# A change to a kernel

A Trainium2 kernel in raw Bass. Each change is traced through the code before it is run; then its result is given, and at the end why.

## The inputs

From the reference program:

~~~python
D_MODEL = 1024
BATCH = 1
SEQ = 256
DEPTH = 2
N_CONV_LAYERS = DEPTH // 2
N_MLA_LAYERS = DEPTH - N_CONV_LAYERS
CONV_WIDTH = 3
V_HEAD_DIM = 128
N_HEADS = D_MODEL // V_HEAD_DIM
QK_NOPE_DIM = 128
QK_ROPE_DIM = 64
KV_LORA_RANK = D_MODEL // 4
Q_LORA_RANK = 3 * D_MODEL // 8
D_FF = -(-8 * D_MODEL // (3 * 256)) * 256
ROPE_THETA = 10000.0
RMS_EPS = 1e-6
Q_BLOCK = 128
DEPTH_2 = 1
CHUNK = 64
LEFT_CHUNKS = 8
A_HEADS = 8
A_HEAD_DIM = 64
A_WIDTH = A_HEADS * A_HEAD_DIM
REL_CLIP = 128
B_HEADS = 4
B_HEAD_DIM = 128
B_WIDTH = B_HEADS * B_HEAD_DIM
CONV_K = 4
PEER_HEADS = 8
N_KEYS = 128
N_EXPERTS = N_KEYS * N_KEYS
PEER_TOPK = 16
D_KEY = 256
PEER_BLOCK = 128
EPS = 1e-6
IN_SIZES = [A_WIDTH, A_WIDTH, A_WIDTH, 2 * B_WIDTH, B_WIDTH, B_WIDTH, B_HEADS, B_HEADS, D_MODEL, D_MODEL]
IN_COLS = sum(IN_SIZES)
_drawn_inputs = setup_inputs
def setup_inputs(seed=0):
    out = dict(first_inputs(seed))
    for name, value in second_inputs(seed + 1).items():
        if name != "x":
            out[name + "_2"] = value
    return out
def setup_inputs(seed=0):
    import zlib
    import numpy as np
    out = dict(_drawn_inputs(seed))
    spreads = {}
    factors = {'conv_ffn_norm_g': 5.12,
     'kv_norm_g': 8.0,
     'kv_latent_norm_g': 8.0,
     'mla_norm_g': 8.0,
     'mla_q_norm_g': 8.0,
     'mla_ffn_norm_g': 5.635,
     'b_ada_2': 3.042,
     'norm1_g_2': 8.0,
     'conv_b_2': 200.0,
     'b_igate_2': 64.0,
     'rel_bias_2': 8.0,
     'mlstm_norm_g_2': 29.341,
     'norm2_g_2': 21.28,
     'final_g_2': 21.281}
    for name, (base, spread) in spreads.items():
        noise = np.random.default_rng([zlib.crc32(name.encode()), seed]).standard_normal(out[name].shape)
        drawn = base * np.exp(spread * noise) if base else spread * noise
        out[name] = __import__('jax').numpy.asarray(drawn.astype(out[name].dtype))
    for name, factor in factors.items():
        out[name] = (out[name] * factor).astype(out[name].dtype)
    return out
~~~

## The kernel

This version passes the check below. Parts that the changes do not touch are left out, as marked.

~~~python
from contextlib import ExitStack
import numpy as np
import concourse.bass as bass
from concourse import mybir
ALU = mybir.AluOpType
ACT = mybir.ActivationFunctionType
F32 = mybir.dt.float32
F32R = mybir.dt.float32r
U32 = mybir.dt.uint32
I32 = mybir.dt.int32
AX = mybir.AxisListType.X
P = 128
T = 256
TB = T // P
D = 1024
DC = D // P
FF = 2816
FT = FF // P
HEADS = 8
# ... lines 20 to 24 left out
CW = 3
CK = 4
AH, AHD = 8, 64
BH, BD = 4, 128
CHUNK, CLIP = 64, 128
PH, NK, TOPK = 8, 128, 16
NEG = -1e30
LOWEST = -3e38
ROUND = 12582912.0
TWO_PI_PARTS = (6.28125, 1.935303211212158203125e-3, 3.9683743166540886e-09)
PI_BELOW = 3.1415925
# ... lines 36 to 42 stand in the diff
for _name, _count in STAGES:
    FIRST[_name] = BLOCKS
# ... lines 45 to 53 stand in the diff
                      ("final", DC), ("norm1", DC), ("norm2", DC), ("final2", DC), ("mlstm", BH), ("c", DC),
                      ("b_ada", 6 * DC), ("conv_w", CW * DC), ("conv2_w", CK * 2 * BH), ("conv2_b", 2 * BH),
                      ("inv_freq", 1)]:
    GAIN[_name] = GAINS
    GAINS += _count
def block_no(const, trip=None, per_trip=1):
    return (const, trip, per_trip)
def number(block):
    const, trip, per_trip = block
    return const if trip is None else const + trip * (RING * per_trip)
def lap(block):
    const, trip, per_trip = block
    return const // RING if trip is None else const // RING + trip * per_trip
def after(block, k):
    return (block[0] + k,) + block[1:]
def wait(eng, sem, value):
# ... lines 70 to 75 stand in the diff
PUT_OFF = NK - RING
KEPT = [126, 127, 125]
EXP_AFTER = 66
CONST = {}
CONSTS = 0
for _name, _count in [("ones", P), ("ident", P), ("iota", P), ("mask", 3 * P), ("upto", P), ("past0", P + 1),
# ... lines 82 to 84 left out
def build(nc, stream, ada, gains, consts, positions, x_in, band_bias, gate_bias, sub_keys, out, put_off):
    with ExitStack() as ctx:
        place = [(nc.sbuf_base + 63) // 64 * 64]
        def sem(name):
            return ctx.enter_context(nc.semaphore(name))
        def sb(name, shape, dt=F32):
            t = nc.alloc_sbuf_tensor_at(name, shape, dt, offset=place[0])
            place[0] += (int(np.prod(shape[1:])) * 4 + 31) // 32 * 32
            assert place[0] <= nc.sbuf_usable_end, (name, place[0])
            return t
        def apart():
            place[0] += (place_of_w + 192 - place[0]) % 512
# ... lines 97 to 99 left out
        wh = sb("wh", [P, RING, 1024], F32R)
        wl = sb("wl", [P, RING, 1024], F32R)
        apart()
        xh = sb("xh", [P, DC, T], F32R)
        xl = sb("xl", [P, DC, T], F32R)
        gv = sb("gv", [P, GAINS])
        mod = sb("mod", [P, 6 * DC])
        modg = sb("modg", [P, 2, DC])
# ... lines 108 to 113 left out
        sd = sb("sd", [P, T])
        rs = sb("rs", [P, T])
# ... lines 116 to 122 left out
        place[0] = peer_at
        hot = sb("hot", [P, 2, 2, 4, P])
        place[0] = cst_at + CONST["mask"][0] * 4
        acts = sb("acts", [P, RING, T])
        assert place[0] <= cst_at + CONSTS * 4
        place[0] = max(arena, peer_at + 8 * P * 4 * 2)
        gates = sb("gates", [P, T, NK])
        place[0] = arena
# ... lines 131 to 133 left out
        sq = sb("sq", [P, DC, T])
        ada_acc = sb("ada_acc", [P, 6, D])
        ada_w = sb("ada_w", [P, 2, D])
        shared = place[0]
        place[0] = arena + 2 * 8192
# ... lines 139 to 142 left out
        place[0] = shared
# ... lines 144 to 163 left out
        place[0] = shared
# ... lines 165 to 179 left out
        st = sb("st", [P, 3 * P])
        hb = sb("hb", [P, TB, BH, BD])
        ms = sb("ms", [P, 10, 2 * BH])
        place[0] = arena + 3 * 8192
        bias = sb("bias", [P, AH, 3 * P])
# ... lines 185 to 191 stand in the diff
        idx = sb("idx", [P, 2 * PH, TOPK], U32)
        idxf = sb("idxf", [P, 2 * PH, TOPK])
        cand = sb("cand", [P, PH, TOPK * TOPK])
        c2 = sb("c2", [P, TOPK * TOPK])
        best = sb("best", [P, TB, PH, TOPK])
        pick = sb("pick", [P, 3, PH, TOPK], U32)
        pickf = sb("pickf", [P, 2, PH, TOPK])
        eq = sb("eq", [P, PH, TOPK, TOPK])
# ... lines 200 to 205 stand in the diff
            return acc[:, j // 2, (j % 2) * T:(j % 2 + 1) * T]
        raw_in = [sem(f"raw_in{i}") for i in range(RING)]
        hi_ready = sem("hi_ready")
        lo_ready = sem("lo_ready")
        block_used = sem("block_used")
# ... lines 211 to 217 left out
        rooted = sem("rooted")
        scaled = sem("scaled")
        normed_hi = sem("normed_hi")
        normed = sem("normed")
# ... lines 222 to 227 left out
        res_add = sem("res_add")
        out_pair = sem("out_pair")
# ... lines 230 to 249 left out
        mixed_lo = sem("mixed_lo")
# ... lines 251 to 280 left out
        m_normed = sem("m_normed")
        m_turned = sem("m_turned")
        m_gated = sem("m_gated")
        m_hi = sem("m_hi")
        m_lo = sem("m_lo")
# ... lines 286 to 291 stand in the diff
        best_sub = sem("best_sub")
        best_exp = sem("best_exp")
        keys_ready = sem("keys_ready")
        keys_turned = sem("keys_turned")
        i_ready = sem("i_ready")
# ... lines 297 to 321 left out
        def normed_before(name):
            return sum(n * k for _, n, k in NORMS[:NORM_NO[name]])
        added = {name: i * DC for i, name in enumerate(["conv_out", "ffn1", "attn_out", "ffn2", "mix_out", "peer"])}
# ... lines 325 to 327 left out
        def _(sp):
# ... lines 329 to 340 left out
            sp.wait_ge(scaled, scaled_before("final2") + DC)
            sp.dma_start(out, sq[:]).then_inc(out_sent, 16)
            sp.wait_ge(out_sent, 16)
        @block.gpsimd
        def _(pool):
            pool.wait_ge(csilu_ready, 1)
            for n in range(6 * DC):
                part, k = divmod(n, DC)
                wait(pool, ada_added, n - 1)
                pool.dma_start(ada_w[:, n % 2], ada[k * P:(k + 1) * P, part * D:(part + 1) * D]).then_inc(ada_in[n % 2], 16)
            pool.wait_ge(mod_summed, 6)
            pool.dma_start(bias[:], band_bias).then_inc(band_in, 16)
# ... lines 353 to 367 left out
        def _(pe):
            def three(out_ap, a_hi, a_lo, b_hi, b_lo, start, stop, skip=False):
                pe.matmul(out_ap, a_hi, b_hi, start=start, stop=False, skip_group_check=skip)
                pe.matmul(out_ap, a_hi, b_lo, start=False, stop=False, skip_group_check=skip)
                return pe.matmul(out_ap, a_lo, b_hi, start=False, stop=stop, skip_group_check=skip)
            def ready(blk):
# ... lines 374 to 396 stand in the diff
                ready(blk)
                for c in range(DC):
                    if first_wait is not None:
                        pe.wait_ge(normed, first_wait + c + 1)
                    for b in range(TB):
                        mm = three(wk[:, bank, b * P:b * P + n], ah[:, c, b * P:(b + 1) * P], al[:, c, b * P:(b + 1) * P],
                                   piece(wh, blk, c * P, c * P + n), piece(wl, blk, c * P, c * P + n),
                                   c == 0 and b == 0, c == DC - 1, skip=True)
                mm.then_inc(block_used, 1)
            def norm_sum(name, c):
                if c == 0:
                    wait(pe, rooted, NORM_NO[name])
                pe.wait_ge(squares, squares_before(name) + c + 1)
                n = NORMS[NORM_NO[name]][1]
# ... lines 411 to 413 left out
            def norm_sums(name, first=0):
                for c in range(first, NORMS[NORM_NO[name]][1]):
                    norm_sum(name, c)
            def conv_tile(c, blk, first):
                wait(pe, gate_copied, c)
# ... lines 419 to 422 left out
                wait(pe, gated, c)
                features(after(blk, 1), 1, xh, xl)
                wait(pe, conved, c)
# ... lines 426 to 429 left out
            def add_out(stage, ah, al, done, count, norm):
                for c in range(DC):
                    blk = block_no(FIRST[stage] + c)
                    if c == 0:
                        pe.wait_ge(done, count)
                    wait(pe, res_add, added[stage] + c - 2 if c >= RING else 0)
                    features(blk, blk[0] % RING, ah, al)
                    if c >= 2:
                        norm_sum(norm, c - 2)
                if norm not in LATE:
                    norm_sums(norm, DC - 2)
# ... lines 441 to 448 left out
            def ffn(stage, norm, turn, beside=None):
                first = FIRST[stage]
                base = turn * FT
                def w2(blk, j, start, stop):
                    ready(blk)
                    pe.wait_ge(hid_lo, base + j + 1)
                    for o in range(DC):
                        mm = three(acc_tile(o), piece(wh, blk, o * P, o * P + P), piece(wl, blk, o * P, o * P + P),
                                   hidh[:], hidl[:], start and o % 2 == 0, stop, skip=True)
                        if stop and o in (1, 3, 5):
                            mm.then_inc(out_pair, 1)
                    mm.then_inc(block_used, 1)
# ... lines 461 to 470 left out
                def triple(j, blk, start):
                    pe.wait_ge(gate_scaled, base + j)
                    features(blk, b0, xh, xl)
                    pe.wait_ge(up_scaled, base + j)
# ... lines 475 to 481 left out
            base = normed_before("mla")
# ... lines 483 to 485 left out
            for k in range(2, 7):
                blk = after(lat0, k)
                wait(pe, lat_read, k - 2)
# ... lines 489 to 495 left out
            pe.wait_ge(normed, normed_before("kvlat") + KC)
            for k in range(4):
# ... lines 498 to 500 left out
                wait(pe, ukv_read, k - 1)
# ... lines 502 to 515 left out
                mm.then_inc(block_used, 1)
# ... lines 517 to 519 left out
            def uq(k):
                blk = block_no(FIRST["uq"] + k)
                if k == 0:
                    pe.wait_ge(normed, normed_before("qlat") + QC)
# ... lines 524 to 531 left out
                mm.then_inc(block_used, 1)
            def latent_scores(i):
                pe.wait_ge(rotated, 1 + i // 4)
                pe.wait_ge(uq_read, i // 2 + 1)
                for b in range(TB):
                    n = (b + 1) * P
                    unit = TB * i + b
                    wait(pe, masked, unit - 1)
                    bank = wk[:, unit % 2, 0:n]
# ... lines 541 to 546 left out
            def latent_turn(i):
                wait(pe, pt_ready, i)
# ... lines 549 to 564 left out
            def out_of_head(i):
                blk = block_no(FIRST["attn_out"] + i)
                ready(blk)
                pe.wait_ge(mixed_lo, i + 1)
                stop = i == HEADS - 1
                for o in range(DC):
                    mm = three(acc_tile(o), piece(wh, blk, o * P, o * P + P), piece(wl, blk, o * P, o * P + P),
                               yh[:, i], yl[:, i], i == 0 and o % 2 == 0, stop, skip=True)
                    if stop and o in (1, 3, 5):
                        mm.then_inc(out_pair, 1)
                mm.then_inc(block_used, 1)
# ... lines 576 to 592 left out
            def band_attention(beside):
# ... lines 594 to 611 left out
                def mix(i):
# ... lines 613 to 615 left out
                    bank = 2 + (i // 2) % 2
                    wait(pe, mixed_lo, HEADS + i // 2 - 1 if i >= 4 else 0)
# ... lines 618 to 639 left out
            def proj(k):
                blk = block_no(FIRST["proj"] + k)
                bank = blk[0] % RING
                if 9 <= k < 17:
# ... lines 644 to 654 left out
                    mm.then_inc(block_used, 1)
# ... lines 656 to 688 left out
            for unit in range(TB * BH):
# ... lines 690 to 702 left out
                wait(pe, m_out, unit)
# ... lines 704 to 706 left out
            norm_sums("final")
            proj(29)
# ... lines 709 to 711 left out
                    mm = pe.transpose(acc[:, i, b * P:(b + 1) * P], hb[:, b, i], const("ident"))
                mm.then_inc(m_turned, 1)
            proj(30)
            pe.wait_ge(rooted, NORM_NO["final"] + 1)
            def two_more(i, half):
# ... lines 717 to 741 stand in the diff
                b, g = divmod(n, 4)
                wait(pe, key_read, n - 3)
                for j in range(4):
                    mm = pe.matmul(acc[:, g, j * P:(j + 1) * P], qp[:, 4 * g + j, b * P:(b + 1) * P], sk[:, 4 * g + j],
# ... lines 746 to 751 stand in the diff
                features(blk, k, xh, xl)
            for i in range(RING):
                early(i, i, block_no(p0 + i))
            with pe.Fori(1, CHOICE // RING) as t:
                for k in range(RING):
# ... lines 757 to 793 left out
            def experts_out(j, k, blk, start, stop):
# ... lines 795 to 799 left out
                mm.then_inc(block_used, 1)
# ... lines 801 to 811 left out
        def _(sc_e):
            def hi(blk):
                n = number(blk)
                sc_e.wait_ge(raw_in[blk[0] % RING], (lap(blk) + 1) * 16)
                wait(sc_e, block_used, n - (RING - 1))
                nc.scalar.activation(wh[:, blk[0] % RING], raw[:, blk[0] % RING], ACT.Copy).then_inc(hi_ready, 1)
            def ahead(blk):
                if blk[1] is None and blk[0] + LEAD >= BLOCKS:
                    return
                hi(after(blk, LEAD))
            def used(blk):
                sc_e.wait_ge(block_used, number(blk) + 1)
            def square(name, c, src, src_sem=None, src_base=0):
                if c == 0:
                    wait(sc_e, normed, normed_before(name))
                if src_sem is not None:
                    sc_e.wait_ge(src_sem, src_base + c + 1)
                if name == "mix":
                    sc_e.wait_ge(gs_ready, 1)
                    nc.scalar.activation(sq[:, c], src[:, c], ACT.Square, scale=gs[:, c:c + 1]).then_inc(squares, 1)
                else:
                    nc.scalar.activation(sq[:, c], src[:, c], ACT.Square).then_inc(squares, 1)
            def norm(name, src, src_sem=None, src_base=0, splits=(), first=0):
                n = NORMS[NORM_NO[name]][1]
                sc0 = scaled_before(name)
                nc.scalar.preload_act_table(ACT.Sqrt)
                for c in range(first, n):
                    square(name, c, src, src_sem, src_base)
                sc_e.wait_ge(summed, NORM_NO[name] + 1)
                eps = cols[:, 4:5] if name == "mix" else cols[:, 0:1]
                nc.scalar.activation(sd[:], norm_bank(name), ACT.Sqrt, bias=eps, scale=1.0 / (n * P)
                                     ).then_inc(rooted, 1)
                if name == "mix":
                    nc.scalar.preload_act_table(ACT.Silu)
                for s, (dst, off, b) in enumerate(splits):
                    for c in range(n):
                        sc_e.wait_ge(scaled, sc0 + s * n + c + 1)
                        if b is None:
                            ins = nc.scalar.activation(dst[:, off + c], sq[:, c], ACT.Copy)
                        else:
                            ins = nc.scalar.activation(dst[:, off + c], sq[:, c], ACT.Identity,
                                                       bias=mod[:, b * DC + c:b * DC + c + 1])
                        ins.then_inc(normed_hi, 1)
            def late_split(name, c, base):
                sc_e.wait_ge(res_add, base + c + 1)
                nc.scalar.activation(xh[:, c], h[:, c], ACT.Copy, scale=gain(name, c)).then_inc(normed_hi, 1)
                square(name, c, h, res_add, base)
            def late_root(name):
                sc_e.wait_ge(summed, NORM_NO[name] + 1)
                n = NORMS[NORM_NO[name]][1]
                nc.scalar.activation(sd[:], norm_bank(name), ACT.Sqrt, bias=cols[:, 0:1], scale=1.0 / (n * P)
                                     ).then_inc(rooted, 1)
# ... lines 864 to 868 left out
            for c in range(DC):
                sc_e.wait_ge(x_landed[c // 4], 16)
                nc.scalar.activation(xh[:, c], h[:, c], ACT.Copy, scale=gain("conv", c)).then_inc(normed_hi, 1)
# ... lines 872 to 882 left out
            nc.scalar.activation(ang[:, 6], ang[:, 4], ACT.Sin, bias=cols[:, 1:2], scale=-1.0).then_inc(trig, 1)
            def conv_tile(c, blk):
# ... lines 885 to 889 left out
                nc.scalar.activation(dst, cv[:, 1], ACT.Copy).then_inc(conved_hi, 1)
# ... lines 891 to 893 left out
            def add_out(stage, norm_name):
                for c in range(DC):
                    ahead(block_no(FIRST[stage] + c))
                    if c >= 1:
                        if norm_name in LATE:
                            late_split(norm_name, c - 1, added[stage])
                        else:
                            square(norm_name, c - 1, h, res_add, added[stage])
                if norm_name in LATE:
                    late_split(norm_name, DC - 1, added[stage])
            add_out("conv_out", "ffn1")
            def ffn(stage, norm_name, turn):
                first = FIRST[stage]
                base = turn * FT
# ... lines 908 to 942 left out
            def mla_hi(c):
                nc.scalar.activation(yh[:, c], h[:, c], ACT.Copy, scale=gain("mla", c)).then_inc(normed_hi, 1)
# ... lines 945 to 949 left out
            nc.scalar.activation(gs[:], gsq[:], ACT.Sqrt).then_inc(gs_ready, 1)
# ... lines 951 to 964 left out
            for c in range(QC):
                sc_e.wait_ge(scaled, scaled_before("qlat") + c + 1)
                nc.scalar.activation(lath[:, KC + c], sq[:, c], ACT.Copy).then_inc(normed_hi, 1)
# ... lines 968 to 970 left out
            def exps(n, h0):
                for b in range(TB):
                    sc_e.wait_ge(masked, TB * n + b + 1)
                    wait(sc_e, turned, n)
                    s = TB * (n - h0) + b
                    nc.scalar.activation(pr[:, b, 0:(b + 1) * P], sc[:, b, 0:(b + 1) * P], ACT.Exp,
                                         bias=stat[:, 0, s:s + 1], accum_out=stat[:, 1, s:s + 1]).then_inc(expd, 1)
            def keep_turned(n, bank):
                sc_e.wait_ge(turned, n + 1)
                wait(sc_e, mixed, n - 1)
                nc.scalar.activation(pt[:, n % 2], bank, ACT.Copy).then_inc(pt_ready, 1)
# ... lines 982 to 992 left out
            for i in range(HEADS + 2):
# ... lines 994 to 999 left out
                if 1 <= i <= HEADS:
                    sc_e.wait_ge(mixed, i)
                    nc.scalar.activation(yh[:, i - 1], wk[:, 3, 0:T], ACT.Copy).then_inc(mixed_hi, 1)
            for c in range(DC):
                late_split("ffn2", c, added["attn_out"])
            def band_attention(beside):
                def keep_hi(j):
                    if j % 2 == 1:
                        sc_e.wait_ge(mixed, HEADS + j + 1)
                        nc.scalar.activation(yh[:, j // 2], acc[:, 2 + (j // 2) % 2, 0:T], ACT.Copy).then_inc(mixed_hi, 1)
# ... lines 1010 to 1021 left out
            def proj(k, load=True):
# ... lines 1023 to 1025 left out
                if k == 0:
                    used(blk)
                    nc.scalar.activation(sv[:], wk[:, blk[0] % RING, 0:T], ACT.Copy).then_inc(gate_kept, 1)
                elif k < 9:
# ... lines 1030 to 1033 left out
                    wait(sc_e, conv2, k - 2)
                    nc.scalar.activation(u[:, k % 2, CK - 1:], wk[:, blk[0] % RING, 0:T], ACT.Copy).then_inc(conv_kept, 1)
                    sc_e.wait_ge(conv_kept, k)
                    nc.scalar.activation(uc[:, CK * (k % 2)], u[:, k % 2, 0:T], ACT.Identity, scale=gv[:, w0:w0 + 1],
                                         bias=gain("conv2_b", c)).then_inc(tapped, 1)
# ... lines 1039 to 1045 left out
                if k in (12, 16):
                    dst = vb[:].rearrange("p b h d -> p b (h d)") if k == 12 else va[:].rearrange("p b h d -> p b (h d)")
                    nc.scalar.activation(dst, wk[:, 0:2], ACT.Copy).then_inc(proj_act, 1)
                elif k < 25:
                    dst = qa[:, k - 17] if k < 21 else ka[:, k - 21]
                    nc.scalar.activation(dst, src, ACT.Copy).then_inc(proj_act, 1)
                else:
                    dst = ob[:, k - 25] if k < 29 else (ga if k < 37 else gb)[:, (k - 29) % DC]
                    nc.scalar.activation(dst, src, ACT.Tanh, scale=0.5).then_inc(proj_act, 1)
                    sc_e.wait_ge(proj_act, k - 14)
                    nc.scalar.activation(dst, dst, ACT.Copy, scale=0.5, bias=0.5).then_inc(sigmoids, 1)
# ... lines 1057 to 1059 left out
            nc.scalar.activation(gw[:, :, 1], gw[:, :, 0], ACT.Exp, scale=-1.0).then_inc(gate_exp, 1)
            sc_e.wait_ge(gate_exp, 1)
            nc.scalar.activation(gw[:, :, 2], gw[:, :, 1], ACT.Ln, bias=cols[:, 3:4]).then_inc(gate_exp, 1)
# ... lines 1063 to 1071 left out
            for unit in range(TB * BH):
# ... lines 1073 to 1076 left out
                wait(sc_e, m_mixed, unit)
                nc.scalar.activation(st[:, 0:n], acc[:, 2, 0:n], ACT.Copy).then_inc(st_ready, 1)
# ... lines 1079 to 1084 left out
                if unit >= 4:
                    square("final", 2 * unit - 8, h)
                    square("final", 2 * unit - 7, h)
            ahead(block_no(FIRST["proj"] + 29))
            sc_e.wait_ge(m_sq, TB * BH)
            nc.scalar.activation(ms[:, 5], ms[:, 4], ACT.Sqrt, bias=cols[:, 0:1], scale=1.0 / BD).then_inc(m_root, 1)
            late_root("final")
            proj(29, load=False)
            proj(30)
            for i in range(BH):
                sc_e.wait_ge(m_gated, i + 1)
# ... lines 1096 to 1111 stand in the diff
                nc.scalar.activation(ks[:, b, 4 * g:4 * g + 4], acc[:, g].rearrange("p (s k) -> p s k", s=4), ACT.Copy
                                     ).then_inc(key_read, 1)
            p0 = FIRST["peer"]
            def activate(blk, i, k):
                used(blk)
                nc.scalar.activation(acts[:, k], wk[:, k, 0:T], ACT.Gelu_apprx_tanh).then_inc(act_ready, 1)
            def gate_group(g, par):
                sc_e.wait_ge(hot_used, g + 1)
                tok = gates[:, bass.ds(g * 4, 4)].rearrange("p t k -> p (t k)")
                nc.scalar.activation(tok, acc[:, 2 + par], ACT.Copy).then_inc(gates_kept, 1)
# ... lines 1122 to 1156 left out
            def weights_hi(j, k, blk):
# ... lines 1158 to 1160 left out
                nc.scalar.activation(ph[:, k], w32[:], ACT.Copy).then_inc(w_hi, 1)
# ... lines 1162 to 1177 left out
        def _(dve):
            v = nc.vector
            done = [0]
            def chain(ins):
                done[0] += 1
                ins.then_inc(step, 1)
                dve.wait_ge(step, done[0])
            def lo(blk):
                s = blk[0] % RING
                dve.wait_ge(hi_ready, number(blk) + 1)
                v.tensor_tensor(wl[:, s], raw[:, s], wh[:, s].bitcast(F32), ALU.subtract).then_inc(lo_ready, 1)
            def ahead(blk):
                if blk[1] is None and blk[0] + LEAD >= BLOCKS:
                    return
                lo(after(blk, LEAD))
            def used(blk):
                dve.wait_ge(block_used, number(blk) + 1)
            def norm(name, src, splits=(), dst=None):
                n = NORMS[NORM_NO[name]][1]
                sc0, hi0 = scaled_before(name), normed_before(name)
                dve.wait_ge(rooted, NORM_NO[name] + 1)
                wait(dve, scaled, sc0)
                wait(dve, normed, hi0)
                chain(v.reciprocal(rs[:], sd[:]))
                def scale(g, c, to):
                    v.scalar_tensor_tensor(out=to, in0=src[:, c], scalar=g(c), in1=rs[:], op0=ALU.mult,
                                           op1=ALU.mult).then_inc(scaled, 1)
                if dst is not None:
                    for c in range(n):
                        scale(dst[0], c, dst[1][:, c])
                    return
                for s, (g, th, tl, off, shift) in enumerate(splits):
                    def rest(c):
                        dve.wait_ge(normed_hi, hi0 + s * n + c + 1)
                        a, b = sq[:, c], th[:, off + c].bitcast(F32)
                        if shift is None:
                            ins = v.tensor_tensor(tl[:, off + c], a, b, ALU.subtract)
                        else:
                            ins = v.scalar_tensor_tensor(out=tl[:, off + c], in0=a, in1=b, op0=ALU.add, op1=ALU.subtract,
                                                         scalar=mod[:, shift * DC + c:shift * DC + c + 1])
                        ins.then_inc(normed, 1)
                    for c in range(n):
                        if s > 0:
                            dve.wait_ge(normed, hi0 + (s - 1) * n + c + 1)
                        scale(g, c, sq[:, c])
                        if c >= 1:
                            rest(c - 1)
                    rest(n - 1)
            def gain_of(name):
                return lambda c: gain(name, c)
            def columns(t, base=0):
                return lambda c: t[:, base + c:base + c + 1]
            def late_rest(name, c, by=None, to_hi=xh, to_lo=xl, off=0):
                dve.wait_ge(normed_hi, normed_before(name) + off + c + 1)
                v.scalar_tensor_tensor(out=to_lo[:, c], in0=h[:, c], scalar=gain(by or name, c), in1=to_hi[:, c].bitcast(F32),
                                       op0=ALU.mult, op1=ALU.subtract).then_inc(normed, 1)
            v.memset(cols[:, 0:1], EPS).then_inc(set_up, 1)
            v.memset(cols[:, 1:2], float(np.pi / 2)).then_inc(set_up, 1)
# ... lines 1236 to 1246 left out
            dve.wait_ge(rooted, NORM_NO["conv"] + 1)
# ... lines 1248 to 1259 left out
            def conv_tile(c, blk):
# ... lines 1261 to 1265 left out
                base = c * (CW + 1)
# ... lines 1267 to 1306 left out
            def add_out(stage, factor=None, beside=None, late=None):
                for c in range(DC):
                    blk = block_no(FIRST[stage] + c)
                    ahead(blk)
                    if beside:
                        beside(c)
                    used(blk)
                    src = wk[:, blk[0] % RING, 0:T]
                    if factor is None:
                        ins = v.tensor_tensor(h[:, c], h[:, c], src, ALU.add)
                    else:
                        ins = v.scalar_tensor_tensor(out=h[:, c], in0=src, scalar=factor(c), in1=h[:, c], op0=ALU.mult,
                                                     op1=ALU.add)
                    ins.then_inc(res_add, 1)
                    if late and c >= 1:
                        late_rest(late, c - 1)
                if late:
                    late_rest(late, DC - 1)
            add_out("conv_out", late="ffn1")
            def ffn(stage, norm_name, turn, pieces_of, late=None, beside=None):
                first = FIRST[stage]
                base = turn * FT
# ... lines 1329 to 1512 left out
            for c in range(DC):
                if c in (0, 2, 4):
                    dve.wait_ge(out_pair, 3 + c // 2 + 1)
                elif c == 6:
                    used(block_no(FIRST["attn_out"] + HEADS - 1))
                v.tensor_tensor(h[:, c], h[:, c], acc_tile(c), ALU.add).then_inc(res_add, 1)
# ... lines 1519 to 1521 left out
            def band_attention(beside):
# ... lines 1523 to 1528 left out
                for i in range(HEADS + 1):
# ... lines 1530 to 1536 left out
                    if j >= 1 and j % 2 == 1:
                        dve.wait_ge(mixed_hi, HEADS + j // 2 + 1)
                        v.tensor_tensor(yl[:, j // 2], acc[:, 2 + (j // 2) % 2, 0:T], yh[:, j // 2].bitcast(F32),
                                        ALU.subtract).then_inc(mixed_lo, 1)
# ... lines 1541 to 1550 left out
                chain(v.tensor_tensor(modg[:, 0], modg[:, 0], gv[:, GAIN["final"]:GAIN["final"] + DC], ALU.mult))
# ... lines 1552 to 1560 left out
            def proj(k):
                blk = block_no(FIRST["proj"] + k)
                ahead(blk)
                if k == 3:
                    dve.wait_ge(band_in, 48)
                    dve.wait_ge(gate_turned, 1)
                    for b in range(TB):
                        v.tensor_tensor(gt[:, b], acc[:, 0, b * P:b * P + 2 * BH], gbias[:], ALU.add).then_inc(gate_biased, 1)
                if 1 <= k < 9:
# ... lines 1570 to 1573 left out
                    for t in range(1, CK):
                        if t == CK - 1:
                            wait(dve, silu2, k - 1)
# ... lines 1577 to 1595 left out
            def m_decays(i):
                wait(dve, decay_sums, TB * i)
# ... lines 1598 to 1647 left out
            for i in range(BH):
                dve.wait_ge(m_turned, i + 1)
                wait(dve, m_lo, i - 1)
                wait(dve, m_hi, i - 1)
# ... lines 1652 to 1654 left out
                v.tensor_tensor(yl[:, 4 + i], uc[:, i % 2], yh[:, 4 + i].bitcast(F32), ALU.subtract).then_inc(m_lo, 1)
            dve.wait_ge(rooted, NORM_NO["final"] + 1)
            wait(dve, scaled, scaled_before("final"))
            chain(v.reciprocal(rs[:], sd[:]))
            def beside_band(i, half):
                if 31 + 2 * i + half < 45:
                    proj(31 + 2 * i + half)
                if half == 1:
                    v.scalar_tensor_tensor(out=h[:, i], in0=h[:, i], scalar=gain("final", i), in1=rs[:], op0=ALU.mult,
                                           op1=ALU.mult).then_inc(scaled, 1)
# ... lines 1665 to 1671 stand in the diff
                v.tensor_tensor(uc[:, 0], ga[:, k], wk[:, b, 0:T], ALU.mult).then_inc(step, 1)
                done[0] += 1
# ... lines 1674 to 1686 stand in the diff
                done[0] += 1
                chain(v.match_replace(spare, out_v[:, 0:8], values, LOWEST))
                chain(v.max(out_v[:, 8:16], spare))
                ins = v.max_index(out_i[:, 8:16], out_v[:, 8:16], spare)
                if last_sem is None:
# ... lines 1692 to 1695 left out
            def spread(ap, dims):
                for d in range(3):
                    if d not in dims:
                        ap = ap.unsqueeze(d + 1)
                return ap.to_broadcast([P, PH, TOPK, TOPK])
# ... lines 1701 to 1705 left out
            for b in range(TB):
# ... lines 1707 to 1722 left out
                v.tensor_tensor(best[:, b], best[:, b], soft[:, b, 0].unsqueeze(2).to_broadcast([P, PH, TOPK]),
                                ALU.subtract).then_inc(best_sub, 1)
# ... lines 1725 to 1775 left out
            def weigh(j, k, lap_no):
# ... lines 1777 to 1782 left out
                wait(dve, w_hi, j)
                wait(dve, w_lo, j)
                g = gates[:, :, bass.ds(key_1, 1)].rearrange("p t a -> p (t a)")
                v.tensor_tensor(w32[:], acts[:, k], g, ALU.mult).then_inc(w_ready, 1)
            def rest(j, k):
                dve.wait_ge(w_hi, j + 1)
                v.tensor_tensor(pl[:, k], w32[:], ph[:, k].bitcast(F32), ALU.subtract).then_inc(w_lo, 1)
# ... lines 1790 to 1805 left out
            for c in range(DC):
                v.scalar_tensor_tensor(out=h[:, c], in0=acc_tile(c), scalar=mod[:, 5 * DC + c:5 * DC + c + 1], in1=h[:, c],
                                       op0=ALU.mult, op1=ALU.add).then_inc(res_add, 1)
            norm("final2", h, dst=(gain_of("final2"), sq))
def pieces(w):
    k, n = w.shape
    return w.reshape(k // P, P, n // P, P).transpose(2, 1, 0, 3).reshape(n // P, P, (k // P) * P)
def padded(w, width):
    return np.concatenate([w, np.zeros(w.shape[:2] + (width - w.shape[2],), np.float32)], axis=2)
def kernel(x, positions, conv_norm_g, conv_w_in, conv_w, conv_w_out, conv_ffn_norm_g, conv_ffn_w13, conv_ffn_w2,
# ... lines 1816 to 1822 left out
    blocks = []
# ... lines 1824 to 1826 left out
    def ffn(w13, w2):
        gu = pieces(f(w13)[0]).reshape(2, FT, P, 1024)
        o = f(w2)[0].reshape(FT, P, D)
        order = [gu[0, 0], gu[1, 0]]
# ... lines 1831 to 1839 left out
    uq = np.concatenate([uq[:, :, NOPE:NOPE + half].reshape(QR, -1), uq[:, :, NOPE + half:].reshape(QR, -1),
                         uq[:, :, :NOPE].reshape(QR, -1)], axis=1)
    uq = pieces(uq).reshape(6, 2, P, QC * P).transpose(0, 2, 1, 3).reshape(6, P, 2 * QC * P)
    ukv = f(w_ukv).reshape(KC, P, HEADS, 2, NOPE)
    ukv = ukv.transpose(3, 2, 1, 0, 4).reshape(2, 2, 4, P, KC, NOPE)
    blocks.append(ukv.transpose(0, 1, 3, 4, 2, 5).reshape(4, P, 1024))
    blocks.append(padded(uq, 1024))
    blocks.append(f(mla_w_o)[0].reshape(HEADS, P, D))
    blocks.append(ffn(mla_ffn_w13, mla_ffn_w2))
    win = f(w_in_2)[0]
    sizes = [512, 512, 512, 1024, 512, 512, BH, BH, D, D]
    qa, ka, va, qkb, vb, ob, ib, fb, ga, gb = np.split(win, np.cumsum(sizes)[:-1], axis=1)
    gate = np.concatenate([ib, fb, np.zeros((D, P - 2 * BH), np.float32)], axis=1)
    blocks.append(pieces(np.concatenate([gate, qkb], axis=1)))
# ... lines 1854 to 1861 stand in the diff
    blocks += [pu, pv[KEPT], pv[:PUT_OFF]]
    stream = np.concatenate(blocks)
    del blocks, pu
    assert stream.shape == (BLOCKS, P, 1024)
    def column(a):
        return f(a).reshape(-1, P).T
    inv_freq = (np.float32(10000.0) ** (-np.arange(0, ROPE, 2, dtype=np.float32) / np.float32(ROPE))).astype(np.float32)
    gains = np.concatenate(
        [column(a) for a in (conv_norm_g, conv_ffn_norm_g, kv_norm_g, mla_norm_g, kv_latent_norm_g, mla_q_norm_g,
                             mla_ffn_norm_g, final_norm_g, norm1_g_2, norm2_g_2, final_g_2, mlstm_norm_g_2, c_2, b_ada_2)]
        + [f(conv_w)[0].reshape(CW, DC, P).transpose(2, 1, 0).reshape(P, -1),
           f(conv_w_2)[0].reshape(CK, 2 * BH, P).transpose(2, 1, 0).reshape(P, -1), column(conv_b_2),
           np.tile(inv_freq, 4)[:, None]], axis=1).astype(np.float32)
# ... lines 1875 to 1899 left out
~~~

## The check

Each version is built for the chip and then run in the instruction-level simulator with its race detector on. The run must end, and the outputs must be finite and agree with the reference within bounds. A version can fail by a data race, a semaphore race, a deadlock, NaN or inf, wrong values, a read of memory that it has not written, or a refusal by the build. The simulator fills memory that was never written with NaN and refuses most reads of bytes that still belong to an earlier tile.

## Change 1, to the kernel above

~~~diff
--- before.py
+++ after.py
@@ -36,7 +36,7 @@
 RING = 3
 LEAD = 2
 STAGES = [("conv_in", 3 * DC), ("conv_out", DC), ("ffn1", 3 * FT), ("latent", 7), ("ukv", 4), ("uq", 6),
-          ("attn_out", DC), ("ffn2", 3 * FT), ("proj", 45), ("branch", DC), ("mix_out", DC),
+          ("attn_out", DC), ("ffn2", 3 * FT), ("proj", 45), ("branch_mix", 2 * DC),
           ("peer_q", 2 * PH), ("peer", 2 * NK)]
 FIRST = {}
 BLOCKS = 0
@@ -45,9 +45,9 @@
     BLOCKS += _count
 MOD_BANK = (FIRST["ffn2"] + 2) % RING
 NORMS = [("conv", DC, 1), ("ffn1", DC, 1), ("mla", DC, 2), ("kvlat", KC, 1), ("qlat", QC, 1), ("ffn2", DC, 1),
-         ("mix", DC, 1), ("final", DC, 0), ("peer", DC, 1), ("final2", DC, 0)]
+         ("mix", DC, 1), ("final", DC, 0), ("peer", DC, 2), ("final2", DC, 0)]
 NORM_NO = {n: i for i, (n, _, _) in enumerate(NORMS)}
-LATE = ["conv", "ffn1", "mla", "ffn2"]
+LATE = ["conv", "ffn1", "mla", "ffn2", "peer"]
 GAIN = {}
 GAINS = 0
 for _name, _count in [("conv", DC), ("ffn1", DC), ("kv", DC), ("mla", DC), ("kvlat", KC), ("qlat", QC), ("ffn2", DC),
@@ -70,6 +70,10 @@
     if isinstance(value, int) and value <= 0:
         return
     eng.wait_ge(sem, value)
+def branch_block(k):
+    return block_no(FIRST["branch_mix"] + max(2 * k - 1, 0))
+def mix_block(k):
+    return block_no(FIRST["branch_mix"] + min(2 * k + 2, 2 * DC - 1))
 CHOICE = 77
 GATE_TRIPS = T // 16
 assert CHOICE + RING * GATE_TRIPS + RING == NK
@@ -185,7 +189,11 @@
         sk = sb("sk", [P, 2 * PH, NK])
         gbias = sb("gbias", [P, 2 * BH])
         place[0] = arena
-        qp = sb("qp", [P, 2 * PH, T])
+        apart()
+        gxh = sb("gxh", [P, DC, 384], F32R)
+        place[0] = shared
+        apart()
+        gxl = sb("gxl", [P, DC, 384], F32R)
         place[0] = shared
         s2 = sb("s2", [P, NK])
         val = sb("val", [P, 2 * PH, TOPK])
@@ -200,6 +208,9 @@
         key = sb("key", [P, TB, 3, PH, TOPK])
         soft = sb("soft", [P, TB, 2, PH])
         ks = sb("ks", [P, TB, 2 * PH, NK])
+        qp = sb("qp", [P, 2 * PH, T])
+        qtmp = sb("qtmp", [P, 2, T])
+        qcol = sb("qcol", [P, 2 * PH])
         wk = ctx.enter_context(nc.psum_tensor("wk", [P, 4, 512], F32))
         acc = ctx.enter_context(nc.psum_tensor("acc", [P, 4, 512], F32))
         def acc_tile(j):
@@ -286,6 +297,11 @@
         branch_sum = sem("branch_sum")
         branch_hi = sem("branch_hi")
         branch_lo = sem("branch_lo")
+        shift_hi = sem("shift_hi")
+        shift_lo = sem("shift_lo")
+        qp_scaled = sem("qp_scaled")
+        qcol_ready = sem("qcol_ready")
+        peer_scaled = sem("peer_scaled")
         qp_ready = sem("qp_ready")
         key_scored = sem("key_scored")
         key_read = sem("key_read")
@@ -374,23 +390,23 @@
                 pe.wait_ge(lo_ready, number(blk) + 1)
             def piece(w, blk, lo, hi):
                 return w[:, blk[0] % RING, lo:hi]
-            def features(blk, bank, ah, al, first_wait=None):
+            def features(blk, bank, ah, al, first_wait=None, n=T):
                 ready(blk)
                 for c in range(DC):
                     if first_wait is not None:
                         pe.wait_ge(normed, first_wait + c + 1)
-                    mm = three(wk[:, bank, 0:T], piece(wh, blk, c * P, c * P + P), piece(wl, blk, c * P, c * P + P),
-                               ah[:, c], al[:, c], c == 0, c == DC - 1)
+                    mm = three(wk[:, bank, 0:n], piece(wh, blk, c * P, c * P + P), piece(wl, blk, c * P, c * P + P),
+                               ah[:, c, 0:n], al[:, c, 0:n], c == 0, c == DC - 1)
                 mm.then_inc(block_used, 1)
-            def two_features(blk, banks, ah, al, first_wait):
+            def two_features(blk, banks, ah, al, first_wait, n=T):
                 ready(blk)
                 ready(after(blk, 1))
                 for c in range(DC):
                     pe.wait_ge(normed, first_wait + c + 1)
                     for k in range(2):
                         b = after(blk, k)
-                        mm = three(wk[:, banks[k], 0:T], piece(wh, b, c * P, c * P + P), piece(wl, b, c * P, c * P + P),
-                                   ah[:, c], al[:, c], c == 0, c == DC - 1)
+                        mm = three(wk[:, banks[k], 0:n], piece(wh, b, c * P, c * P + P), piece(wl, b, c * P, c * P + P),
+                                   ah[:, c, 0:n], al[:, c, 0:n], c == 0, c == DC - 1)
                         if c == DC - 1:
                             mm.then_inc(block_used, 1)
             def tokens(blk, bank, ah, al, n, first_wait=None):
@@ -717,25 +733,44 @@
                 if 31 + 2 * i + half < 45:
                     proj(31 + 2 * i + half)
             band_attention(two_more)
-            pe.wait_ge(mixed_lo, HEADS + AH // 2)
             pe.wait_ge(m_lo, BH)
             pe.wait_ge(proj_act, 30)
-            for k in range(DC):
-                blk = block_no(FIRST["branch"] + k)
+            def branch(k):
+                blk = branch_block(k)
                 ready(blk)
                 wait(pe, branch_sum, k - 1)
-                for s in range(2):
+                for s in (1, 0):
                     for c in range(4):
                         at = (4 * s + c) * P
+                        if k == 0 and s == 0:
+                            pe.wait_ge(mixed_lo, HEADS + c + 1)
                         mm = three(wk[:, 2 * (k % 2) + s, 0:T], piece(wh, blk, at, at + P), piece(wl, blk, at, at + P),
                                    yh[:, 4 * s + c], yl[:, 4 * s + c], c == 0, c == 3)
                 mm.then_inc(block_used, 1)
-            add_out("mix_out", xh, xl, branch_lo, DC, "peer")
-            base = normed_before("peer")
-            for k in range(2 * PH):
-                blk = block_no(FIRST["peer_q"] + k)
+            def mix_out(k):
+                blk = mix_block(k)
+                ready(blk)
+                pe.wait_ge(branch_lo, k + 1)
+                stop = k == DC - 1
+                for o in range(DC):
+                    mm = three(acc_tile(o), piece(wh, blk, o * P, o * P + P), piece(wl, blk, o * P, o * P + P),
+                               xh[:, k], xl[:, k], k == 0 and o % 2 == 0, stop, skip=True)
+                    if stop and o in (1, 3, 5):
+                        mm.then_inc(out_pair, 1)
+                mm.then_inc(block_used, 1)
+            branch(0)
+            for k in range(1, DC):
+                branch(k)
+                mix_out(k - 1)
+            mix_out(DC - 1)
+            q0 = block_no(FIRST["peer_q"])
+            pe.wait_ge(shift_lo, 1)
+            two_features(q0, [q0[0] % RING, (q0[0] + 1) % RING], gxh, gxl, normed_before("peer"), T + 2)
+            norm_sums("peer")
+            for k in range(2, 2 * PH):
+                blk = after(q0, k)
                 wait(pe, qp_ready, k - 2)
-                features(blk, blk[0] % RING, xh, xl, base if k == 0 else None)
+                features(blk, blk[0] % RING, gxh, gxl, n=T + 2)
             pe.wait_ge(qp_ready, 2 * PH)
             pe.wait_ge(band_in, 48)
             for n in range(4 * TB):
@@ -746,6 +781,7 @@
                                    start=True, stop=True)
                 mm.then_inc(key_scored, 1)
             p0 = FIRST["peer"]
+            pe.wait_ge(normed, normed_before("peer") + 2 * DC)
             def early(i, k, blk):
                 if not isinstance(i, int) or i >= RING:
                     pe.wait_ge(act_ready, i + (1 - RING))
@@ -1096,16 +1132,37 @@
                 nc.scalar.activation(yh[:, 4 + i], uc[:, i % 2], ACT.Copy).then_inc(m_hi, 1)
             band_attention(lambda i, half: proj(31 + 2 * i + half) if 31 + 2 * i + half < 45 else None)
             for k in range(DC):
-                ahead(block_no(FIRST["branch"] + k))
+                ahead(branch_block(k))
+                if k >= 1:
+                    ahead(mix_block(k - 1))
                 sc_e.wait_ge(branch_sum, k + 1)
                 nc.scalar.activation(xh[:, k], uc[:, 2], ACT.Copy).then_inc(branch_hi, 1)
-            add_out("mix_out", "peer")
-            norm("peer", h, res_add, 4 * DC, splits=[(xh, 0, 3)], first=DC - 1)
+            ahead(mix_block(DC - 1))
+            nc.scalar.preload_act_table(ACT.Sqrt)
+            sc_e.wait_ge(block_used, number(mix_block(DC - 2)) + 1)
+            nc.scalar.activation(gxh[:, :, T:T + 2], mod[:, 3 * DC:4 * DC].unsqueeze(2).to_broadcast([P, DC, 2]), ACT.Copy
+                                 ).then_inc(shift_hi, 1)
+            for c in range(DC):
+                sc_e.wait_ge(res_add, added["mix_out"] + c + 1)
+                nc.scalar.activation(gxh[:, c, 0:T], h[:, c], ACT.Copy, scale=modg[:, 1, c:c + 1]).then_inc(normed_hi, 1)
+                square("peer", c, h, res_add, added["mix_out"])
+            q0 = block_no(FIRST["peer_q"])
+            ahead(q0)
+            late_root("peer")
             for k in range(2 * PH):
-                blk = block_no(FIRST["peer_q"] + k)
-                ahead(blk)
+                blk = after(q0, k)
+                if k > 0:
+                    ahead(blk)
                 used(blk)
-                nc.scalar.activation(qp[:, k], wk[:, blk[0] % RING, 0:T], ACT.Copy).then_inc(qp_ready, 1)
+                nc.scalar.activation(qcol[:, k:k + 1], wk[:, blk[0] % RING, T:T + 1], ACT.Copy).then_inc(qcol_ready, 1)
+                if 6 <= k < 6 + DC:
+                    c = k - 6
+                    sc_e.wait_ge(peer_scaled, c + 1)
+                    nc.scalar.activation(xh[:, c], sq[:, c], ACT.Identity, bias=mod[:, 3 * DC + c:3 * DC + c + 1]
+                                         ).then_inc(normed_hi, 1)
+                sc_e.wait_ge(qp_scaled, k + 1)
+                sc_e.wait_ge(qcol_ready, k + 1)
+                nc.scalar.activation(qp[:, k], qtmp[:, k % 2], ACT.Identity, bias=qcol[:, k:k + 1]).then_inc(qp_ready, 1)
             for n in range(4 * TB):
                 b, g = divmod(n, 4)
                 sc_e.wait_ge(key_scored, n + 1)
@@ -1665,7 +1722,7 @@
             band_attention(beside_band)
             dve.wait_ge(sigmoids, 20)
             for k in range(DC):
-                blk = block_no(FIRST["branch"] + k)
+                blk = branch_block(k)
                 ahead(blk)
                 used(blk)
                 b = 2 * (k % 2)
@@ -1674,13 +1731,51 @@
                 chain(v.tensor_tensor(uc[:, 1], gb[:, k], wk[:, b + 1, 0:T], ALU.mult))
                 wait(dve, branch_lo, k)
                 v.tensor_tensor(uc[:, 2], uc[:, 0], uc[:, 1], ALU.add).then_inc(branch_sum, 1)
+                if k >= 1:
+                    ahead(mix_block(k - 1))
                 dve.wait_ge(branch_hi, k + 1)
                 v.tensor_tensor(xl[:, k], uc[:, 2], xh[:, k].bitcast(F32), ALU.subtract).then_inc(branch_lo, 1)
             dve.wait_ge(scaled, scaled_before("final") + DC)
-            add_out("mix_out", columns(mod, 2 * DC))
-            norm("peer", h, splits=[(columns(modg[:, 1]), xh, xl, 0, 3)])
+            ahead(mix_block(DC - 1))
+            dve.wait_ge(shift_hi, 1)
+            v.tensor_tensor(gxl[:, :, T:T + 2], mod[:, 3 * DC:4 * DC].unsqueeze(2).to_broadcast([P, DC, 2]),
+                            gxh[:, :, T:T + 2].bitcast(F32), ALU.subtract).then_inc(shift_lo, 1)
+            def peer_rest(c):
+                dve.wait_ge(normed_hi, normed_before("peer") + c + 1)
+                v.scalar_tensor_tensor(out=gxl[:, c, 0:T], in0=h[:, c], scalar=modg[:, 1, c:c + 1],
+                                       in1=gxh[:, c, 0:T].bitcast(F32), op0=ALU.mult, op1=ALU.subtract).then_inc(normed, 1)
+            for c in range(DC):
+                if c in (0, 2, 4):
+                    dve.wait_ge(out_pair, 9 + c // 2 + 1)
+                elif c == 6:
+                    used(mix_block(DC - 1))
+                v.scalar_tensor_tensor(out=h[:, c], in0=acc_tile(c), scalar=mod[:, 2 * DC + c:2 * DC + c + 1], in1=h[:, c],
+                                       op0=ALU.mult, op1=ALU.add).then_inc(res_add, 1)
+                if c >= 1:
+                    peer_rest(c - 1)
+            peer_rest(DC - 1)
+            q0 = block_no(FIRST["peer_q"])
+            ahead(q0)
+            dve.wait_ge(rooted, NORM_NO["peer"] + 1)
+            chain(v.reciprocal(rs[:], sd[:]))
+            def peer_scale(c):
+                v.scalar_tensor_tensor(out=sq[:, c], in0=h[:, c], scalar=modg[:, 1, c:c + 1], in1=rs[:], op0=ALU.mult,
+                                       op1=ALU.mult).then_inc(peer_scaled, 1)
+            def true_rest(c):
+                dve.wait_ge(normed_hi, normed_before("peer") + DC + c + 1)
+                v.scalar_tensor_tensor(out=xl[:, c], in0=sq[:, c], in1=xh[:, c].bitcast(F32), op0=ALU.add, op1=ALU.subtract,
+                                       scalar=mod[:, 3 * DC + c:3 * DC + c + 1]).then_inc(normed, 1)
             for k in range(2 * PH):
-                ahead(block_no(FIRST["peer_q"] + k))
+                blk = after(q0, k)
+                if k > 0:
+                    ahead(blk)
+                if 6 <= k < 6 + DC:
+                    peer_scale(k - 6)
+                used(blk)
+                wait(dve, qp_ready, k - 1)
+                v.tensor_tensor(qtmp[:, k % 2], rs[:], wk[:, blk[0] % RING, 0:T], ALU.mult).then_inc(qp_scaled, 1)
+                if 6 <= k < 6 + DC:
+                    true_rest(k - 6)
             def top16(values, spare, out_v, out_i, last_sem=None):
                 chain(v.max(out_v[:, 0:8], values))
                 v.max_index(out_i[:, 0:8], out_v[:, 0:8], values).then_inc(step, 1)
@@ -1854,8 +1949,12 @@
     for v in (vb, va):
         blocks.append(v.reshape(4, 2, P, 512).transpose(0, 2, 1, 3).reshape(4, P, 1024))
     blocks.append(pieces(np.concatenate([qa, ka, ob, ga, gb], axis=1)))
-    blocks.append(np.concatenate([pieces(f(w_branch_a_2)[0]), pieces(f(w_branch_b_2)[0])], axis=2))
-    blocks.append(pieces(f(w_out_2)[0]))
+    branch = np.concatenate([pieces(f(w_branch_a_2)[0]), pieces(f(w_branch_b_2)[0])], axis=2)
+    mix = f(w_out_2)[0].reshape(DC, P, D)
+    order = [branch[0]]
+    for k in range(1, DC):
+        order += [branch[k], mix[k - 1]]
+    blocks.append(np.stack(order + [mix[DC - 1]]))
     blocks.append(pieces(f(w_peer_q_2)[0]))
     pu = f(peer_u_2)[0].reshape(NK, NK, DC, P).transpose(0, 3, 2, 1).reshape(NK, P, 1024)
     pv = f(peer_v_2)[0].reshape(NK, NK, D)
~~~

### Trace

1. The hunks in order.
- STAGES merges branch and mix_out into "branch_mix" (16 blocks). NORMS gives "peer" two parts and LATE gains "peer".
- `branch_block` and `mix_block` are new.
- gxh goes at arena and gxl at shared. qp moves behind ks, with qtmp and qcol after it.
- Five semaphores are new.
- `features` and `two_features` take n.
- PE interleaves branch with mix_out into acc; peer_q reads gxh/gxl at 258 columns.
- ACT makes gxh, qcol, qp and the true xh.
- DVE makes gxl, h, qtmp and the true xl.
- The host reorders the blocks.

2. Do the indices match the host order? Stage totals give FIRST branch_mix = 234 and peer_q = 250, unchanged in total. Branch blocks are 234, 235, 237 ... 247; mix blocks are 236, 238 ... 248, then `min(16, 15)` gives 249. The host list is branch0, branch1, mix0, ..., branch7, mix6, mix7. They agree. Each mix block is `w_out` rows k by all D, which suits accumulation over k into eight acc tiles.

3. Can the ring lock up?
- ACT trip 0: `ahead(234)` splits 236 once block_used is 234.
- Trip 1 splits 237 (block_used 235) and 238 (236) before waiting for branch_sum 2. PE reaches mix_out(0) with branch_lo 1, given in trip 0.
- Trip 7: `ahead(247)` splits 249 after 246 is used. `ahead(248)` splits 250 after branch(7) at 247.
- `ahead(249)` splits 251 after mix_out(6), which needs branch_lo 7 only. DVE issues its matching lo before its own later waits.
- `ahead(q0)` splits 252 after 249 is used, and mix_out(7) needs branch_lo 8, already given.

The ring moves.

4. Are acc banks free at mix_out(0)? Band readers of acc end with mixed_lo, and branch(0) waits for HEADS+1..HEADS+4 in its s=0 part. The moved wait lets s=1 write wk bank 1 earlier. Blocks 231, 232 and 233 (proj 42 to 44) held wk banks 0, 1 and 2, and `pe.wait_ge(proj_act, 30)` covers ACT's reads through proj 44. yh[4..7] are covered by `m_lo >= BH`. Bank 3 is touched first in branch(1), after all four mixed_lo waits.

5. Accumulation flags: k=0 starts only for even o, clearing each bank once. Odd tiles find clear bits and overwrite. The Trainium skill's PSUM page describes this as valid for disjoint columns. Stops raise out_pair three times; earlier uses total 9, so DVE's 10, 11 and 12 each cover the bank of tiles 0-1, 2-3 and 4-5, and `used(249)` covers the last. No PE write meets a DVE read in one bank.

6. Is gxh laid over live data? It takes 8*384*4 = 12288 bytes from arena, plus less than 512 of padding. The buffers at the arena start are left out. If they are yh and yl, their last reader is branch(7), and ACT waits `block_used` for block 248, which follows it. Main columns come after res_add. gxl at shared overlays data of the proj and mLSTM phases. Branch reads of ga and gb are chained on step. The last `xl[:, 7]` read of uc is not waited for before the two shift columns are written, and uc's place is left out.

7. Space: shared begins near arena+57344 by the visible sizes. The group with ks is about 43 KiB, and qp, qtmp and qcol add 18496 bytes, ending near arena+120000.

8. Matmul legality: 258 fp32 columns are 1032 bytes, inside one bank. Stationary pieces are unchanged. gxh columns T and T+1 are written before reading: PE waits shift_lo, which follows shift_hi. All eight chunks of columns 0..255 are awaited in `two_features`.

9. Does the algebra hold? PE yields W·(modg·h) in columns 0..255 and W·shift in column 256. qtmp multiplies the first by rs, equal across partitions if the norm sum broadcasts; qcol adds the second per feature. That equals W·(modg·h·rs + shift), the old value. The split carries high and low parts of both.

10. Norm counters. normed rises 8 in peer_rest and 8 in true_rest, matching n*k = 16, so final2's c==0 wait covers every true_rest. `scaled` is no longer raised by peer. `scaled_before` is left out, and other LATE norms take the same route without `scaled`. Before reciprocal writes rs, the kept wait on scaled for "final" covers its readers. `square` writes sq after the final root. `peer_scale` overwrites sq after rooted, hence after PE's sums.

11. peer_q loop.
- k=0: banks 1 and 2 come from `two_features`; DVE writes qtmp[0], then ACT adds qcol.
- k=3: PE reuses bank 1 after qp_ready 1, implying both readers of block 250 ended.
- k=6: DVE peer_scale(0), qtmp, then true_rest(0) awaits normed_hi. ACT's xh write comes before its qp_scaled wait and, of DVE's turn k=6, needs only peer_scaled 1. No cycle.
- k=13 does c=7. k=15 waits qp_ready 14 for qtmp[1].

xh's former readers ended with mix_out(7). PE's expert blocks await normed plus 16.

12. Can ACT and DVE read one PSUM bank together? ACT reads `wk[:, bank, T:T+1]` after `used(blk)`; DVE reads columns 0..255 of the same bank after `used(blk)` and qp_ready k-1. Nothing orders these two. The PSUM page of the Trainium skill says read against read by these engines collides on silicon. The bytes are disjoint and neither side writes, so this is no data race in values; whether the check counts it as a bank conflict is not settled by the printed lines. It stays the open exposure.

13. key_scored writes acc after qp_ready 16, beyond DVE's h additions. qp is complete by then.

14. Weighing: ring, flags, counters and algebra close. The riskiest access is the shared-bank read of step 12; each of its writers is ordered by `used(blk)` and qp_ready, and only two reads overlap. The forecast leans to a pass, with a bank conflict as the main alternative.

Verdict before the run: it passes the check (chance of passing: 62 in 100).

### Result

The version failed with a data race.

~~~text
PsumBankConflict: PSUM bank conflict (core 0): DVE READ(wk) and the earlier Activation READ(wk) both use PSUM bank 1, partitions 0-31, and nothing orders them: the earlier instruction is Activation instruction #676 and engine DVE is only synchronized with Activation instructions through #675.
Prior Instruction I-6281 : ACT Activation wait:S[block_used]>=251 out=[dt.float32@qcol_137_set:[[16, 128], [1, 1]]] in=[dt.float32@wk_set+768:[[2048, 128], [1, 1]], 0, 1, 0] func=ActivationFunctionType.Copy  update:S[qcol_ready]++1
Current Instruction I-8986 : DVE TensorTensor wait:S[block_used]>=251 out=[dt.float32@qtmp_136_set:[[512, 128], [1, 256]]] in=[dt.float32@rs_64_set:[[256, 128], [1, 256]], dt.float32@wk_set+512:[[2048, 128], [1, 256]]] op=AluOpType.mult  update:S[qp_scaled]++1
~~~

## Trying a fix

Step 12 found this: Activation #676, I-6281, reads `wk` column 256 (offset 768) for `qcol`, and DVE I-8986 reads columns 0 to 255 (offset 512) of bank 1. Both wait only for `block_used` 251. DVE must also wait for `qcol_ready` k + 1.

~~~diff
--- before.py
+++ after.py
@@ -1774,4 +1774,5 @@
                 used(blk)
                 wait(dve, qp_ready, k - 1)
+                dve.wait_ge(qcol_ready, k + 1)
                 v.tensor_tensor(qtmp[:, k % 2], rs[:], wk[:, blk[0] % RING, 0:T], ALU.mult).then_inc(qp_scaled, 1)
                 if 6 <= k < 6 + DC:
~~~

Each `qtmp` read now follows the `qcol` read of its bank; the next `qcol` read there comes three turns later, after `qp_scaled` covers the DVE read. No cycle appears: `qcol` k needs only `qp_scaled` k and earlier, and `peer_scale` stands before the new wait. A hidden fault may remain in `scaled_before` or in overlays resting on left-out lines, but the printed counts agree, so a pass is likely. Chance of passing: 84 in 100.

The patched version passed the check.

The run confirms that ordering ACT's `qcol` read before DVE's `qtmp` read removes the conflict; the patched version was not run on a chip. The wait cures the fault and gives up the overlap of those two reads. DVE's `used(blk)` is kept, though the new wait already implies it. "`qcol` k needs only `qp_scaled` k and earlier" is false: it also waits for `block_used` through `used(blk)`, and from turn 7 on it stands behind ACT's earlier `peer_scaled` waits. These need nothing from DVE beyond the turns before k, so there is still no cycle.

## Why change 1 failed

The Trainium skill's PSUM page decides the case: two engines may not use one bank × quadrant at once, reads against reads and disjoint columns included. Before the change ACT alone read the `peer_q` banks. A run on a chip could go wrong: the page measures such overlaps raising `PSUM_COLLISION`, status 1004, with readers mostly getting wrong data. Whether this one-column read would overlap the DVE read in time on a chip was not tried.

The trace in hindsight. Step 12 named the exact pair, wrote "Nothing orders these two", and cited the page that calls it a collision. It then held that "whether the check counts it as a bank conflict is not settled by the printed lines", and step 14 forecast a pass. The check's description does not name PSUM bank conflicts, but the result counts this one as a data race. The rule on reads already stood in step 12 and should have turned the forecast. Step 12 also called the case "no data race in values", while the page says that colliding readers mostly get wrong data.

Step 6 rests on left-out lines for the place of `uc`; the run of the patched version reported nothing there.

To carry over. When a second engine starts to use a PSUM bank, look for waits that order its accesses against the first engine's, directly or through other waits, even where both only read. Separate columns do not make them safe within one bank and quadrant.
